# A change to a kernel

A Trainium2 kernel in raw Bass. Each change is traced through the code before it is run; then its result is given, and at the end why.

## The inputs

From the reference program:

~~~python
D_MODEL = 1024
BATCH = 1
SEQ = 256
DEPTH = 1
HEAD_DIM = 64
NSA_HEADS = 8
NSA_GROUPS = 2
NSA_REP = NSA_HEADS // NSA_GROUPS
CMP_BLOCK = 32
CMP_STRIDE = 16
CMP_HIDDEN = 256
SEL_BLOCK = 64
SEL_TOPK = 16
NSA_WINDOW = 512
NSA_QBLOCK = 128
SWA_HEADS = 8
SWA_KV_HEADS = 2
SWA_REP = SWA_HEADS // SWA_KV_HEADS
SWA_WINDOW = 128
SWA_QBLOCK = 128
D_FF = 4 * D_MODEL
NUM_BUCKETS = 32
MAX_DISTANCE = 1024
N_BIAS_HEADS = NSA_HEADS + SWA_HEADS
RMS_EPS = 1e-6
NSA_Q_DIM = NSA_HEADS * HEAD_DIM
NSA_KV_DIM = NSA_GROUPS * HEAD_DIM
SWA_Q_DIM = SWA_HEADS * HEAD_DIM
SWA_KV_DIM = SWA_KV_HEADS * HEAD_DIM
IN_SIZES = (NSA_Q_DIM,) + (NSA_KV_DIM,) * 6 + (3 * NSA_HEADS, SWA_Q_DIM, SWA_KV_DIM, SWA_KV_DIM, D_MODEL, D_MODEL)
IN_DIM = int(sum(IN_SIZES))
IN_OFFSETS = tuple(int(o) for o in np.cumsum(IN_SIZES)[:-1])
EPS = 1e-6
POOL_WINDOWS = (2, 4, 8, 16)
POOL_GROUPS = 4
POOL_WIDTH = D_MODEL // 2
POOL_GROUP_DIM = POOL_WIDTH // POOL_GROUPS
DN_HEADS = 8
CONV_WIDTH = 4
def setup_inputs(seed=0):
    out = dict(first_inputs(seed))
    for name, value in second_inputs(seed + 1).items():
        if name != "x":
            out[name + "_2"] = value
    return out
def setup_inputs(seed=0):
    import zlib
    import numpy as np
    out = dict(_drawn_inputs(seed))
    spreads = {}
    factors = {'attn_sinks': 6.288, 'dn_norm_w_2': 4.043, 'ffn_norm_w_2': 2.957}
    for name, (base, spread) in spreads.items():
        noise = np.random.default_rng([zlib.crc32(name.encode()), seed]).standard_normal(out[name].shape)
        drawn = base * np.exp(spread * noise) if base else spread * noise
        out[name] = jnp.asarray(drawn.astype(out[name].dtype))
    for name, factor in factors.items():
        out[name] = (out[name] * factor).astype(out[name].dtype)
    return out
~~~

## The kernel

This version passes the check below. Parts that the changes do not touch are left out, as marked.

~~~python
import math
import numpy as np
import concourse.bass as bass
from concourse import mybir
from concourse.alu_op_type import AluOpType as ALU
F32 = mybir.dt.float32
U32 = mybir.dt.uint32
ACT = mybir.ActivationFunctionType
AX = mybir.AxisListType.X
P = 128
SEQ = 256
TT = SEQ // P
D = 1024
KC = D // P
HEADS = 8
HD = 64
CMP_BLOCK, CMP_STRIDE = 32, 16
N_CMP = (SEQ - CMP_BLOCK) // CMP_STRIDE + 1
D_FF = 4 * D
EPS = 1e-6
MASKED = -1e30
BIAS_ROW = 384
POOL_WINDOWS = (2, 4, 8, 16)
CONV_TAPS = 4
CHUNK = 64
N_CHUNKS = SEQ // CHUNK
LEVELS = 6
UNITS = TT * HEADS
N_KEYS = 128
TOPK = 16
SLAB = 4096
RING = 3
GATHER = 8
_c = 0
CONST = {}
for _name, _n in (("ident", P), ("ones", P), ("tri", P), ("strict_neg", P), ("chunk_ones", P),
# ... lines 37 to 41 left out
N_CONST = _c
_c = 0
PARAM = {}
# ... lines 45 to 48 left out
    PARAM[_name] = (_c, _n)
    _c += _n
N_PARAM = _c
N_SLABS = 54
def t5_bucket_bounds():
    first = list(range(16))
    for b in range(16, 32):
        first.append(math.ceil(16 * 64 ** ((b - 16) / 16) - 1e-6))
    return first
def shape_constants():
    out = np.zeros((P, N_CONST), np.float32)
    def put(name, a):
        lo, n = CONST[name]
        out[:, lo:lo + n] = np.asarray(a, np.float32).reshape(-1, n)
    i, j = np.arange(P)[:, None], np.arange(P)[None, :]
    same = (i // CHUNK) == (j // CHUNK)
    put("ident", np.eye(P))
    put("ones", np.ones((P, P)))
    put("tri", same & (i <= j))
    put("strict_neg", -1.0 * (same & (i > j)))
    put("chunk_ones", same)
    put("levels", np.stack([(i >> (k + 1) == j >> (k + 1)) & ((i >> k) & 1 == 1) & ((j >> k) & 1 == 0)
                            for k in range(LEVELS)], 1).reshape(P, -1))
    n = np.arange(16)
    t = (np.arange(TT)[None, :, None] * P + np.arange(P)[:, None, None])
    seen = (n * CMP_STRIDE + CMP_BLOCK - 1 <= t) & (n < N_CMP)
    put("cmp_neg", np.where(seen, 0.0, MASKED).reshape(P, -1))
    put("cmp_keep", seen.reshape(P, -1))
    put("head_diag", (np.arange(P)[:, None] // 16) == np.arange(HEADS)[None, :])
    count = np.stack([1.0 / np.minimum(np.arange(1, 17), w) for w in POOL_WINDOWS])
    put("inv_count", np.broadcast_to(count.reshape(1, -1), (P, 4 * 16)))
    put("inv_window", np.broadcast_to(1.0 / np.array(POOL_WINDOWS), (P, 4)))
    put("eps", np.full((P, 1), EPS))
    put("eps_dk", np.full((P, 1), EPS * 128))
    put("neg_half", np.full((P, 16), -0.5))
    put("iota", np.broadcast_to(n, (P, 16)))
    hot = np.zeros((P, 2, BIAS_ROW), np.float32)
    dist = 255 - np.arange(BIAS_ROW)
    bucket = np.searchsorted(np.array(t5_bucket_bounds()), np.maximum(dist, 0), side="right") - 1
    for table, limit in enumerate((10 ** 6, 128)):
        ok = (dist >= 0) & (dist < limit)
        hot[bucket[ok], table, np.arange(BIAS_ROW)[ok]] = 1.0
        hot[32, table, ~ok] = 1.0
    put("buckets", hot)
    return out
def build(nc, x, consts, params, gains, weights, expert_down, expert_up, out):
    def sb(name, shape, dt=F32):
        return nc.alloc_sbuf_tensor(name, shape, dt)
    cst = sb("constants", [P, N_CONST])
    par = sb("parameters", [P, N_PARAM])
    ring = sb("weight_ring", [P, RING, SLAB])
    h_tok = sb("residual", [P, TT, D])
# ... lines 101 to 103 left out
    WORK = 30240
    work = sb("work", [P, WORK])
    small = sb("small", [P, 384])
    psum = nc.alloc_psum_tensor("psum", [P, 8, 512], F32)
    bias_dram = nc.dram_tensor("bias_rows_dram", [2, HEADS, P, BIAS_ROW], F32)
    def C(name):
        lo, n = CONST[name]
        return cst[:, lo:lo + n]
    def PR(name):
        lo, n = PARAM[name]
        return par[:, lo:lo + n]
    def view(tensor, lo, *dims):
        n = int(np.prod(dims))
        names = [f"d{i}" for i in range(len(dims))]
        v = tensor[:, lo:lo + n]
        if len(dims) == 1:
            return v
        return v.rearrange(f"p ({' '.join(names)}) -> p {' '.join(names)}",
                           **{a: s for a, s in zip(names[1:], dims[1:])})
    def bc(ap, shape, axis):
        return ap.unsqueeze(axis).to_broadcast(shape)
# ... lines 125 to 153 left out
    X = view(work, 0, UNITS, P)
    XT = view(work, 2048, UNITS, P)
# ... lines 156 to 180 left out
    xn = view(work, 0, TT, D)
    q_peer = view(work, 2048, 16, SEQ)
    key_scores = view(work, 6144, UNITS, 2, N_KEYS)
    up_tail = view(work, 10240, 4, D)
    y_acc = view(work, 14336, TT, D)
    dot_junk = view(work, 16384, D)
    normed3 = view(work, 17408, TT, D)
    routing = 19456
    left = view(work, routing, 2, N_KEYS)
    cand = view(work, routing + 256, 16, 16)
    cand_left = view(work, routing + 512, 256)
# ... lines 192 to 197 left out
    pos_i = view(work, routing + 1408, 2, 16).bitcast(U32)
    pos_f = view(work, routing + 1440, 2, 16)
    picked = view(work, routing + 1472, 2, 16)
    expert = view(work, routing + 1504, 2, 16).bitcast(U32)
    expert_later = view(work, routing + 1680, 2, 16).bitcast(U32)
    gate_e = view(work, routing + 1536, 3, 16)
    gate_s = view(work, routing + 1584, 3, 2)
    dots = view(work, routing + 1600, 2, 16)
    acts = view(work, routing + 1632, 2, 16)
    coef = view(work, routing + 1664, 2, 16)
    diags = view(work, routing + 1712, GATHER, P)
    ring_flat = ring[:, :, :].rearrange("p a b -> p (a b)")
    down_rows = view(ring_flat, 0, GATHER, D)
    def up_row(s):
        return ring_flat[:, (8 + s) * D:(9 + s) * D] if s < 4 else up_tail[:, s - 4, :]
    row_max = small[:, 0:8]
    neg_max = small[:, 8:16]
    denom = small[:, 16:24]
# ... lines 216 to 238 left out
    def S(name):
        if name not in sems:
            sems[name] = nc.alloc_semaphore(name)
        return sems[name]
    bank_full = [nc.alloc_semaphore(f"bank{b}_full") for b in range(8)]
    bank_free = [nc.alloc_semaphore(f"bank{b}_free") for b in range(8)]
    slab_in = [nc.alloc_semaphore(f"slab{r}_loaded") for r in range(RING)]
    down_in = [nc.alloc_semaphore(f"down_row{s}_loaded") for s in range(GATHER)]
    up_in = [nc.alloc_semaphore(f"up_row{s}_loaded") for s in range(GATHER)]
    filled = {}
    fills = [0] * 8
    slab_last = []
    def full(eng, name, bank=0):
        b, n = filled[name, bank]
        eng.wait_ge(bank_full[b], n)
        return psum[:, b, :]
    def freeing(eng):
        def free(ins, name, bank=0):
            b, n = filled[name, bank]
            ins.then_inc(bank_free[b], 1)
            eng.wait_ge(bank_free[b], n)
        return free
    signalled = {}
    def landed(eng, name):
        signalled[name] = signalled.get(name, 0) + 1
        eng.wait_ge(S(name), signalled[name])
    def drained(eng, name, bank=0):
        b, n = filled[name, bank]
        eng.wait_ge(bank_free[b], n)
    ATT = ((0, 1), (1, 1), (2, 1), (0, 0), (1, 0), (2, 0))
    def att_banks(t):
        return 4 if t else 2
    block = nc.Block()
    with block as block:
        @block.tensor
        def _(pe):
            next_bank = [0]
            slab_n = [0]
            def open_bank(name, i=0):
                b = next_bank[0]
                next_bank[0] = (b + 1) % 8
                if fills[b]:
                    pe.wait_ge(bank_free[b], fills[b])
                fills[b] += 1
                filled[name, i] = (b, fills[b])
                return psum[:, b, :]
            def close_bank(ins, name, i=0):
                ins.then_inc(bank_full[filled[name, i][0]], 1)
            def take_slab():
                n = slab_n[0]
                slab_n[0] += 1
                pe.wait_ge(slab_in[n % RING], 16 * (n // RING + 1))
                return ring[:, n % RING, :]
            def slab_read(name, i=0):
                slab_last.append(filled[name, i])
            def mm(o, l, r, start=True, stop=True):
                return nc.tensor.matmul(o, l, r, start=start, stop=stop)
            ident = C("ident")
            def transposes(name, src, n_banks=4):
                for i in range(n_banks):
                    ps = open_bank(name, i)
                    for a in range(2):
                        for t in range(TT):
                            c = 2 * i + a
                            ins = nc.tensor.transpose(ps[:, a * SEQ + t * P:a * SEQ + (t + 1) * P],
                                                      src[:, t, c * P:(c + 1) * P], ident)
                    close_bank(ins, name, i)
            def feature_major(name, moving, kcs, groups=4, last=True):
                w = take_slab().rearrange("p (k n) -> p k n", k=kcs)
                n_banks = (groups + 1) // 2
                for i in range(n_banks):
                    ps = open_bank(name, i)
                    for a in range(min(2, groups - 2 * i)):
                        f = (2 * i + a) * P
                        for k in range(kcs):
                            ins = mm(ps[:, a * SEQ:(a + 1) * SEQ], w[:, k, f:f + P], moving[:, k, :], k == 0, k == kcs - 1)
                    close_bank(ins, name, i)
                slab_read(name, n_banks - 1)
# ... lines 317 to 442 left out
            def up_proj(name, src, kcs):
                w = take_slab().rearrange("p (k n) -> p k n", k=kcs)
                for i in range(4):
                    ps = open_bank(name, i)
                    for a in range(2):
                        f = (2 * i + a) * P
                        for k in range(kcs):
                            ins = mm(ps[:, a * SEQ:(a + 1) * SEQ], w[:, k, f:f + P], src[:, k, :], k == 0, k == kcs - 1)
                    close_bank(ins, name, i)
                slab_read(name, 3)
# ... lines 453 to 499 left out
            def square_sums(s):
                pe.wait_ge(S("squares_ready"), s + 1)
                for i in range(2):
                    ps = open_bank(f"ssq{s}", i)
                    for a in range(2):
                        ins = mm(ps[:, a * SEQ:(a + 1) * SEQ], C("ones"), square_buf[:, s % 2, 2 * i + a, :])
                    close_bank(ins, f"ssq{s}", i)
# ... lines 507 to 653 left out
                drained(pe, "ffn_T", i)
            for s in range(4):
                feature_major(f"query{s}", uT, KC)
            keys = take_slab().rearrange("p (a n) -> p a n", n=N_KEYS)
            for s in range(4):
                for i in range(2):
                    drained(pe, f"query{s}", i)
            for t in range(TT):
                for i in range(4):
                    ps = open_bank(f"key_scores{t}", i)
                    for a in range(4):
                        hh = 4 * i + a
                        ins = mm(ps[:, a * P:(a + 1) * P], q_peer[:, hh, t * P:(t + 1) * P], keys[:, hh, :])
                    close_bank(ins, f"key_scores{t}", i)
            for t in range(TT):
                for i in range(4):
                    drained(pe, f"key_scores{t}", i)
            def up_step(n, par, first):
                if not first:
                    pe.wait_ge(S("y_added"), n - 1)
                for i in range(TOPK):
                    s = i % GATHER
                    pe.wait_ge(S("diag_ready"), n * TOPK + i + 1)
                    pe.wait_ge(up_in[s], n * 32 + (16 if i < GATHER else 32))
                    for half in range(2):
                        ins = mm(psum[:, 2 * par + half, :], diags[:, s, :], up_row(s)[:, half * 512:(half + 1) * 512],
                                 i == 0, i == TOPK - 1)
                    ins.then_inc(S("up_used"), 1)
            up_step(0, 0, True)
            up_step(1, 1, True)
            for m in range(1, 7):
                up_step(m * 2, 0, False)
                up_step(m * 2 + 1, 1, False)
            up_step(14, 0, False)
            up_step(15, 1, False)
        @block.vector
        def _(dve):
            free = freeing(dve)
            chained = [0]
            V = nc.vector
            def settle(ins):
                chained[0] += 1
                ins.then_inc(S("vector_chain"), 1)
                dve.wait_ge(S("vector_chain"), chained[0])
            def normalise(n, width, src, dst, gain=None):
                for t in range(TT):
                    last = V.tensor_tensor_reduce(out=sq_scratch(n), in0=src[:, t, :], in1=src[:, t, :], scale=1.0, scalar=0.0,
                                                  op0=ALU.mult, op1=ALU.add, accum_out=stat[:, 0, n, t:t + 1])
                    settle(last)
                V.tensor_scalar(stat[:, 1, n, 0:TT], stat[:, 0, n, 0:TT], 1.0 / width, EPS, ALU.mult, ALU.add)\
                    .then_inc(S("variance_ready"), 1)
                landed(dve, "variance_ready")
                dve.wait_ge(S("rstd_ready"), n + 1)
                for t in range(TT):
                    r = stat[:, 2, n, t:t + 1]
                    if gain is None:
                        last = V.tensor_scalar(dst[:, t, :], src[:, t, :], r, None, ALU.mult)
                    else:
                        last = V.scalar_tensor_tensor(out=dst[:, t, :], in0=src[:, t, :], scalar=r, in1=gain, op0=ALU.mult, op1=ALU.mult)
                return last
            def sq_scratch(n):
                return dot_junk if n >= 6 else (work[:, 28256:29280] if n == 4 else sq_junk)
            def drain_T(name, gain):
                g = PR(gain)
                for i in range(4):
                    ps = full(dve, name, i)
                    free(V.tensor_tensor(uT[:, 2 * i:2 * i + 2, :], ps.rearrange("p (a n) -> p a n", a=2),
                                         bc(g[:, 2 * i:2 * i + 2], [P, 2, SEQ], 2), ALU.mult), name, i)
# ... lines 722 to 895 left out
            def l2_scale(s):
                for i in range(2):
                    drained(dve, f"ssq{s}", i)
                settle(V.reciprocal(norm_buf, norm_buf))
                V.tensor_tensor(post[:, 4 * s:4 * s + 4, :], post[:, 4 * s:4 * s + 4, :], norm_buf, ALU.mult)\
                    .then_inc(S("normalised_ready"), 1)
                landed(dve, "normalised_ready")
# ... lines 903 to 984 left out
                V.tensor_tensor(XT[:, u, :], level_L[:, G % 2, :, :], bc(C("ident"), [P, 4, P], 1), ALU.add)
                ps = full(dve, "level0", G).rearrange("p (a n) -> p a n", a=4)
                free(V.tensor_tensor(X[:, u, :], ps, bc(C("ident"), [P, 4, P], 1), ALU.add), "level0", G)
# ... lines 988 to 1062 left out
                    free(V.tensor_tensor(hcol, ps, hcol, ALU.add), "mix_out", i)
                    drained(dve, "mix_out", i)
            dve.wait_ge(S("gains_loaded"), 32)
            normalise(6, D, h_tok, xn, gain_bc[:, 0, :]).then_inc(S("normed_ready"), 1)
            landed(dve, "normed_ready")
            def route(n, par, chain):
                for half in range(2):
                    values = key_scores_of(n, half)
                    chain(V.max(top_v[:, half, 0:8], values))
                    chain(V.match_replace(left[:, half, :], top_v[:, half, 0:8], values, -3e38))
                    chain(V.max(top_v[:, half, 8:16], left[:, half, :]))
                    V.max_index(top_i[:, half, 0:8], top_v[:, half, 0:8], values)
                    chain(V.max_index(top_i[:, half, 8:16], top_v[:, half, 8:16], left[:, half, :]))
                V.tensor_copy(top_f, top_i)
                chain(V.tensor_tensor(cand, bc(top_v[:, 0, :], [P, 16, 16], 2), bc(top_v[:, 1, :], [P, 16, 16], 1), ALU.add))
                cf = cand.rearrange("p a b -> p (a b)")
                chain(V.max(best_v[:, 0:8], cf))
                chain(V.match_replace(cand_left, best_v[:, 0:8], cf, -3e38))
                chain(V.max(best_v[:, 8:16], cand_left))
                V.max_index(best_pos[:, 0:8], best_v[:, 0:8], cf)
                chain(V.max_index(best_pos[:, 8:16], best_v[:, 8:16], cand_left))
                V.tensor_scalar(gate_e[:, par, :], best_v, best_v[:, 0:1], None, ALU.subtract)
                V.tensor_scalar(pos_i[:, 0, :], best_pos, 4, None, ALU.logical_shift_right)
                chain(V.tensor_scalar(pos_i[:, 1, :], best_pos, 15, None, ALU.bitwise_and))
                chain(V.tensor_copy(pos_f, pos_i))
                for half in range(2):
                    last = V.tensor_tensor(hot[:, half, :, :], bc(pos_f[:, half, :], [P, 16, 16], 2), bc(C("iota"), [P, 16, 16], 1), ALU.is_equal)
                chain(last)
                for half in range(2):
                    last = V.tensor_tensor(hot[:, half, :, :], hot[:, half, :, :], bc(top_f[:, half, :], [P, 16, 16], 1), ALU.mult)
                chain(last)
                chain(V.reduce_sum(picked, hot, AX))
                return V.scalar_tensor_tensor(out=expert[:, par, :], in0=picked[:, 0, :], scalar=float(N_KEYS), in1=picked[:, 1, :],
                                              op0=ALU.mult, op1=ALU.add)
            ks_flat = work[:, 6144:6144 + UNITS * 2 * N_KEYS]
            def key_scores_of(n, half):
                if isinstance(n, int):
                    return key_scores[:, n, half, :]
                return ks_flat[:, bass.ds(n * (2 * N_KEYS) + half * N_KEYS, N_KEYS)]
            def tile_rows(flat, t, lo, size):
                if isinstance(t, int):
                    return flat[:, t * D + lo:t * D + lo + size]
                return flat[:, bass.ds(t * D + lo, size)]
            xn_flat = work[:, 0:TT * D]
            y_flat = work[:, 14336:14336 + TT * D]
            for t in range(TT):
                for i in range(4):
                    drained(dve, f"key_scores{t}", i)
            settle(V.memset(y_flat, 0.0))
            class Chain:
                def __init__(self, sem, base):
                    self.sem, self.base, self.n = sem, base, 0
                def __call__(self, ins):
                    self.n += 1
                    ins.then_inc(self.sem, 1)
                    dve.wait_ge(self.sem, self.base + self.n)
            ROUTE_CHAIN = 18
            def do_route(n, par):
                chain = Chain(S("route_chain"), n * ROUTE_CHAIN)
                route(n, par, chain).then_inc(S("routed"), 1)
                landed(dve, "routed")
                assert chain.n == ROUTE_CHAIN, chain.n
            def do_dots(n, par, t):
                for i in range(TOPK):
                    s = i % GATHER
                    dve.wait_ge(down_in[s], n * 32 + (16 if i < GATHER else 32))
                    if i >= 1:
                        dve.wait_ge(S("dots_done"), n * TOPK + i)
                    V.tensor_tensor_reduce(out=dot_junk, in0=tile_rows(xn_flat, t, 0, D), in1=down_rows[:, s, :], scale=1.0, scalar=0.0,
                                           op0=ALU.mult, op1=ALU.add, accum_out=dots[:, par, i:i + 1]).then_inc(S("dots_done"), 1)
                    landed(dve, "dots_done")
            def do_coefs(n, par):
                chain = Chain(S("coef_chain"), n * 2)
                dve.wait_ge(S("gate_exp_ready"), n + 1)
                chain(V.reciprocal(gate_s[:, par, 1:2], gate_s[:, par, 0:1]))
                dve.wait_ge(S("gelu_ready"), n + 1)
                chain(V.tensor_scalar(acts[:, par, :], acts[:, par, :], gate_s[:, par, 1:2], None, ALU.mult))
                V.tensor_copy(expert_later[:, par, :], expert[:, par, :])
                V.tensor_tensor(coef[:, par, :], acts[:, par, :], gate_e[:, par, :], ALU.mult).then_inc(S("coef_ready"), 1)
                landed(dve, "coef_ready")
            def do_y(n, par, t):
                dve.wait_ge(S("up_used"), (n + 1) * TOPK)
                for half in range(2):
                    y = tile_rows(y_flat, t, half * 512, 512)
                    last = V.tensor_tensor(y, psum[:, 2 * par + half, :], y, ALU.add)
                last.then_inc(S("y_added"), 1)
                landed(dve, "y_added")
            do_route(0, 0)
            do_route(1, 1)
            do_dots(0, 0, 0)
            do_coefs(0, 0)
            def step(n, par, t_next, t_prev, first=False, routes=True, more=True):
                if routes:
                    do_route(n + 2, par)
                if not first:
                    do_y(n - 1, 1 - par, t_prev)
                if more:
                    do_dots(n + 1, 1 - par, t_next)
                    do_coefs(n + 1, 1 - par)
            step(0, 0, 0, 0, first=True)
            step(1, 1, 0, 0)
            for m in range(1, 7):
                step(m * 2, 0, m // 4, (m - 1) // 4)
                step(m * 2 + 1, 1, (m + 1) // 4, m // 4)
            step(14, 0, 1, 1, routes=False)
            step(15, 1, 1, 1, routes=False, more=False)
            do_y(15, 1, 1)
            dve.wait_ge(S("y_added"), UNITS)
            for t in range(TT):
                last = V.tensor_tensor(h_tok[:, t, :], h_tok[:, t, :], y_acc[:, t, :], ALU.add)
            settle(last)
            normalise(7, D, h_tok, normed3, gain_bc[:, 1, :]).then_inc(S("result_ready"), 1)
            landed(dve, "result_ready")
        @block.scalar
        def _(act):
            free = freeing(act)
            A = nc.scalar
            def copy(out_, in_, scale=1.0):
                return A.activation(out_, in_, ACT.Copy, scale=scale)
            act.dma_start(cst[:, :], consts).then_inc(S("constants_loaded"), 16)
            act.dma_start(par[:, :], params).then_inc(S("parameters_loaded"), 16)
            for table in range(2):
                if table:
# ... lines 1186 to 1220 left out
            def att_probs_T(n):
                for b in range(att_banks(ATT[n][1])):
                    ps = full(act, f"probs_T{n}", b)
                    free(copy(probs_T[:, b * 512:(b + 1) * 512], ps), f"probs_T{n}", b)
            def drain_gate(name, dst, s, func=ACT.Sigmoid):
                for i in range(2):
                    ps = full(act, name, i)
                    free(A.activation(dst[:, 4 * s + 2 * i:4 * s + 2 * i + 2, :].rearrange("p a n -> p (a n)"), ps, func), name, i)
# ... lines 1229 to 1283 left out
            def drain_qkv(s):
                for i in range(2):
                    ps = full(act, f"qkv{s}", i)
                    c = 4 * s + 2 * i
                    free(copy(pre[:, c:c + 2, 3:3 + SEQ], ps.rearrange("p (a n) -> p a n", a=2)), f"qkv{s}", i)
            def silu(s):
                act.wait_ge(S("conv_ready"), s + 1)
                a = post[:, 4 * s:4 * s + 4, :].rearrange("p a n -> p (a n)")
                A.activation(a, a, ACT.Silu).then_inc(S("silu_ready"), 1)
                landed(act, "silu_ready")
            def norms(s):
                if s:
                    act.wait_ge(S("normalised_ready"), s)
                for i in range(2):
                    ps = full(act, f"ssq{s}", i)
                    q = s >= 2
                    free(A.activation(norm_buf[:, 2 * i:2 * i + 2, :].rearrange("p a n -> p (a n)"), ps, ACT.Sqrt,
                                      bias=C("eps_dk") if q else C("eps"), scale=128.0 if q else 1.0), f"ssq{s}", i)
# ... lines 1302 to 1376 left out
            for i in range(4):
                ps = full(act, "ffn_T", i)
                free(copy(uT[:, 2 * i:2 * i + 2, :].rearrange("p a n -> p (a n)"), ps), "ffn_T", i)
            for s in range(4):
                for i in range(2):
                    ps = full(act, f"query{s}", i)
                    free(copy(q_peer[:, 4 * s + 2 * i:4 * s + 2 * i + 2, :].rearrange("p a n -> p (a n)"), ps), f"query{s}", i)
            for t in range(TT):
                for i in range(4):
                    ps = full(act, f"key_scores{t}", i)
                    a = key_scores[:, t * HEADS + 2 * i:t * HEADS + 2 * i + 2, :, :].rearrange("p u a n -> p (u a n)")
                    free(copy(a, ps), f"key_scores{t}", i)
            def gate_exp(n, par):
                act.wait_ge(S("routed"), n + 1)
                A.activation(gate_e[:, par, :], gate_e[:, par, :], ACT.Exp, accum_out=gate_s[:, par, 0:1]).then_inc(S("gate_exp_ready"), 1)
                landed(act, "gate_exp_ready")
            def gelu(n, par):
                act.wait_ge(S("dots_done"), (n + 1) * TOPK)
                A.activation(acts[:, par, :], dots[:, par, :], ACT.Gelu).then_inc(S("gelu_ready"), 1)
                landed(act, "gelu_ready")
            def diagonals(n, par, first=False):
                act.wait_ge(S("coef_ready"), n + 1)
                for i in range(TOPK):
                    if not first or i >= GATHER:
                        act.wait_ge(S("up_used"), n * TOPK + i - GATHER + 1)
                    A.activation(diags[:, i % GATHER, :], C("ident"), ACT.Copy, scale=coef[:, par, i:i + 1]).then_inc(S("diag_ready"), 1)
                    landed(act, "diag_ready")
            def step(n, par, first=False, routes=True, more=True):
                if routes:
                    gate_exp(n + 2, par)
                diagonals(n, par, first)
                if more:
                    gelu(n + 1, 1 - par)
            gate_exp(0, 0)
            gate_exp(1, 1)
            gelu(0, 0)
            step(0, 0, first=True)
            step(1, 1)
            for m in range(1, 7):
                step(m * 2, 0)
                step(m * 2 + 1, 1)
            step(14, 0, routes=False)
            step(15, 1, routes=False, more=False)
        @block.gpsimd
        def _(pool):
            free = freeing(pool)
            G_ = nc.gpsimd
            def rstd(n, width=TT):
                pool.wait_ge(S("variance_ready"), n + 1)
                G_.tensor_tensor(stat[:, 2, n, 0:width], stat[:, 1, n, 0:width], C("neg_half")[:, 0:width], ALU.pow)\
                    .then_inc(S("rstd_ready"), 1)
                landed(pool, "rstd_ready")
            pool.wait_ge(S("constants_loaded"), 16)
            for n in range(5):
                rstd(n)
            for s in range(4):
                pool.wait_ge(S("silu_ready"), s + 1)
                if s >= 2:
                    full(pool, f"ssq{s - 2}", 1)
# ... lines 1436 to 1464 left out
            rstd(6)
            def gather(table, dst, index, sem):
                G_.indirect_dma_start(out=dst, out_offset=None, in_=table,
                                      in_offset=bass.IndirectOffsetOnAxis(ap=index, axis=0)).then_inc(sem, 16)
            def down(n, par, i, first=False):
                if i == 0:
                    pool.wait_ge(S("routed"), n + 1)
                if not first or i >= GATHER:
                    pool.wait_ge(S("dots_done"), n * TOPK + i - GATHER + 1)
                gather(expert_down, down_rows[:, i % GATHER, :], expert[:, par, i:i + 1], down_in[i % GATHER])
            def up(n, par, i, first=False):
                if i == 0:
                    pool.wait_ge(S("coef_ready"), n + 1)
                if not first or i >= GATHER:
                    pool.wait_ge(S("up_used"), n * TOPK + i - GATHER + 1)
                gather(expert_up, up_row(i % GATHER), expert_later[:, par, i:i + 1], up_in[i % GATHER])
            def step(n, par, first=False, more=True):
                for i in range(TOPK):
                    up(n, par, i, first)
                    if more:
                        down(n + 1, 1 - par, i)
            for i in range(TOPK):
                down(0, 0, i, first=True)
            step(0, 0, first=True)
            step(1, 1)
            for m in range(1, 7):
                step(m * 2, 0)
                step(m * 2 + 1, 1)
            step(14, 0)
            step(15, 1, more=False)
            rstd(7)
        @block.sync
        def _(sp):
            sp.dma_start(h_tok[:, :, :], x.rearrange("(t p) d -> p t d", p=P)).then_inc(S("x_loaded"), 16)
            for n in range(N_SLABS):
                if n >= RING:
                    b, v = slab_last[n - RING]
                    if b == "mlp":
                        sp.wait_ge(S("mlp_out_slab_read"), v)
                    else:
                        sp.wait_ge(bank_full[b], v)
                sp.dma_start(ring[:, n % RING, :], weights[n]).then_inc(slab_in[n % RING], 16)
                if n == 3:
                    sp.dma_start(gain_bc[:, :, :], gains[0:2].unsqueeze(0).to_broadcast([P, 2, D])).then_inc(S("gains_loaded"), 16)
                if n == 40:
                    sp.wait_ge(S("residual_updated"), 2)
                    sp.dma_start(gain_bc[:, :, :], gains[2:4].unsqueeze(0).to_broadcast([P, 2, D])).then_inc(S("gains_loaded"), 16)
            sp.wait_ge(S("result_ready"), 1)
            sp.dma_start(out.rearrange("(t p) d -> p t d", p=P), normed3).then_inc(S("result_stored"), 16)
            sp.wait_ge(S("result_stored"), 16)
def lay_out(a):
    w1 = a["w_in"][0]
    w2 = a["w_in_2"][0]
    def slab(w, k=KC):
        w = np.pad(w, ((0, 0), (0, SLAB // k - w.shape[1])))
        return w.reshape(k, P, -1).transpose(1, 0, 2).reshape(P, -1)
# ... lines 1521 to 1524 left out
    slabs = [
        slab(paired(0)),
        slab(np.concatenate([at(768, 128), at(1024, 128), at(1816, 128)], 1)),
        slab(np.concatenate([at(896, 128), at(1152, 128), at(1944, 128), at(1280, 24)], 1)),
        slab(paired(1304)),
        slab(at(2072, 512)), slab(at(2584, 512)),
# ... lines 1531 to 1539 left out
    cols = [k0, k0 + 512, q0, q0 + 512, v0, v0 + 512, 0, z0, z0 + 512, ga0, ga0 + 512, gb0, gb0 + 512]
# ... lines 1541 to 1544 left out
    slabs += [slab(a["peer_w_query_2"][0][:, s * 512:(s + 1) * 512]) for s in range(4)]
    keys = np.stack([a["peer_keys_1_2"][0], a["peer_keys_2_2"][0]], 1)
    keys = keys.reshape(16, N_KEYS, P).transpose(2, 0, 1).reshape(P, -1)
    slabs.append(np.pad(keys, ((0, 0), (0, SLAB - keys.shape[1]))))
    assert len(slabs) == N_SLABS
    par = np.zeros((P, N_PARAM), np.float32)
    def put(name, v):
        lo, n = PARAM[name]
        v = np.asarray(v)
        par[:v.shape[0], lo:lo + n] = v.reshape(v.shape[0], n)
# ... lines 1555 to 1572 left out
    put("pool_w", a["pool_w_2"][0].transpose(1, 0, 2))
    gains = np.stack([a["norm_mix_post"][0], a["norm_mlp_post"][0], a["ffn_norm_w_2"][0], a["final_norm_w_2"]])
    return {
        "x": a["x"][0], "constants": shape_constants(), "parameters": par, "gains": gains, "weights": np.stack(slabs),
        "expert_down": a["peer_down_2"][0], "expert_up": a["peer_up_2"][0],
    }
def kernel(**inputs):
    import concourse.bacc as bacc
    from concourse.bass_utils import run_bass_kernel_spmd
    arrays = {k: np.ascontiguousarray(v) for k, v in lay_out({k: np.asarray(v) for k, v in inputs.items()}).items()}
    nc = bacc.Bacc("TRN2", target_bir_lowering=False, num_devices=1)
    args = [nc.dram_tensor(f"{name}_dram", v.shape, mybir.dt.from_np(v.dtype), kind="ExternalInput").ap()
            for name, v in arrays.items()]
    out = nc.dram_tensor("out_dram", (SEQ, D), F32, kind="ExternalOutput").ap()
    build(nc, *args, out)
    r = run_bass_kernel_spmd(nc, [{f"{name}_dram": v for name, v in arrays.items()}], core_ids=[0])
    return r.results[0]["out_dram"].reshape(1, SEQ, D)
~~~

## The check

Each version is built for the chip and then run in the instruction-level simulator with its race detector on. The run must end, and the outputs must be finite and agree with the reference within bounds. A version can fail by a data race, a semaphore race, a deadlock, NaN or inf, wrong values, a read of memory that it has not written, or a refusal by the build. The simulator fills memory that was never written with NaN and refuses most reads of bytes that still belong to an earlier tile.

## Change 1, to the kernel above

~~~diff
--- before.py
+++ after.py
@@ -49,7 +49,7 @@
     PARAM[_name] = (_c, _n)
     _c += _n
 N_PARAM = _c
-N_SLABS = 54
+N_SLABS = 53
 def t5_bucket_bounds():
     first = list(range(16))
     for b in range(16, 32):
@@ -91,7 +91,7 @@
         hot[32, table, ~ok] = 1.0
     put("buckets", hot)
     return out
-def build(nc, x, consts, params, gains, weights, expert_down, expert_up, out):
+def build(nc, x, consts, params, gains, weights, keys_in, expert_down, expert_up, out):
     def sb(name, shape, dt=F32):
         return nc.alloc_sbuf_tensor(name, shape, dt)
     cst = sb("constants", [P, N_CONST])
@@ -182,7 +182,7 @@
     q_peer = view(work, 2048, 16, SEQ)
     key_scores = view(work, 6144, UNITS, 2, N_KEYS)
     up_tail = view(work, 10240, 4, D)
-    y_acc = view(work, 14336, TT, D)
+    keys = view(work, 14336, 16, N_KEYS)
     dot_junk = view(work, 16384, D)
     normed3 = view(work, 17408, TT, D)
     routing = 19456
@@ -198,14 +198,13 @@
     pos_i = view(work, routing + 1408, 2, 16).bitcast(U32)
     pos_f = view(work, routing + 1440, 2, 16)
     picked = view(work, routing + 1472, 2, 16)
-    expert = view(work, routing + 1504, 2, 16).bitcast(U32)
-    expert_later = view(work, routing + 1680, 2, 16).bitcast(U32)
+    expert = view(work, routing + 1744, 4, 16).bitcast(U32)
     gate_e = view(work, routing + 1536, 3, 16)
     gate_s = view(work, routing + 1584, 3, 2)
     dots = view(work, routing + 1600, 2, 16)
     acts = view(work, routing + 1632, 2, 16)
     coef = view(work, routing + 1664, 2, 16)
-    diags = view(work, routing + 1712, GATHER, P)
+    diags = view(work, routing + 1824, GATHER, P)
     ring_flat = ring[:, :, :].rearrange("p a b -> p (a b)")
     down_rows = view(ring_flat, 0, GATHER, D)
     def up_row(s):
@@ -654,38 +653,30 @@
                 drained(pe, "ffn_T", i)
             for s in range(4):
                 feature_major(f"query{s}", uT, KC)
-            keys = take_slab().rearrange("p (a n) -> p a n", n=N_KEYS)
-            for s in range(4):
+                if s == 0:
+                    pe.wait_ge(S("keys_loaded"), 16)
                 for i in range(2):
                     drained(pe, f"query{s}", i)
+                for t in range(TT):
+                    ps = open_bank(f"key_scores{s}", t)
+                    for a in range(4):
+                        hh = 4 * s + a
+                        ins = mm(ps[:, a * P:(a + 1) * P], q_peer[:, hh, t * P:(t + 1) * P], keys[:, hh, :])
+                    close_bank(ins, f"key_scores{s}", t)
             for t in range(TT):
-                for i in range(4):
-                    ps = open_bank(f"key_scores{t}", i)
-                    for a in range(4):
-                        hh = 4 * i + a
-                        ins = mm(ps[:, a * P:(a + 1) * P], q_peer[:, hh, t * P:(t + 1) * P], keys[:, hh, :])
-                    close_bank(ins, f"key_scores{t}", i)
-            for t in range(TT):
-                for i in range(4):
-                    drained(pe, f"key_scores{t}", i)
-            def up_step(n, par, first):
-                if not first:
-                    pe.wait_ge(S("y_added"), n - 1)
+                for half in range(2):
+                    open_bank("y", 2 * t + half)
+            def up_step(n, t, first=False, last=False):
                 for i in range(TOPK):
                     s = i % GATHER
                     pe.wait_ge(S("diag_ready"), n * TOPK + i + 1)
                     pe.wait_ge(up_in[s], n * 32 + (16 if i < GATHER else 32))
                     for half in range(2):
-                        ins = mm(psum[:, 2 * par + half, :], diags[:, s, :], up_row(s)[:, half * 512:(half + 1) * 512],
-                                 i == 0, i == TOPK - 1)
+                        ins = mm(psum[:, filled["y", 2 * t + half][0], :], diags[:, s, :], up_row(s)[:, half * 512:(half + 1) * 512],
+                                 first and i == 0, last and i == TOPK - 1)
                     ins.then_inc(S("up_used"), 1)
-            up_step(0, 0, True)
-            up_step(1, 1, True)
-            for m in range(1, 7):
-                up_step(m * 2, 0, False)
-                up_step(m * 2 + 1, 1, False)
-            up_step(14, 0, False)
-            up_step(15, 1, False)
+            for n in range(UNITS):
+                up_step(n, n % 2, first=n < TT, last=n >= UNITS - TT)
         @block.vector
         def _(dve):
             free = freeing(dve)
@@ -1067,7 +1058,7 @@
             landed(dve, "normed_ready")
             def route(n, par, chain):
                 for half in range(2):
-                    values = key_scores_of(n, half)
+                    values = key_scores[:, n, half, :]
                     chain(V.max(top_v[:, half, 0:8], values))
                     chain(V.match_replace(left[:, half, :], top_v[:, half, 0:8], values, -3e38))
                     chain(V.max(top_v[:, half, 8:16], left[:, half, :]))
@@ -1092,23 +1083,8 @@
                     last = V.tensor_tensor(hot[:, half, :, :], hot[:, half, :, :], bc(top_f[:, half, :], [P, 16, 16], 1), ALU.mult)
                 chain(last)
                 chain(V.reduce_sum(picked, hot, AX))
-                return V.scalar_tensor_tensor(out=expert[:, par, :], in0=picked[:, 0, :], scalar=float(N_KEYS), in1=picked[:, 1, :],
+                return V.scalar_tensor_tensor(out=expert[:, n % 4, :], in0=picked[:, 0, :], scalar=float(N_KEYS), in1=picked[:, 1, :],
                                               op0=ALU.mult, op1=ALU.add)
-            ks_flat = work[:, 6144:6144 + UNITS * 2 * N_KEYS]
-            def key_scores_of(n, half):
-                if isinstance(n, int):
-                    return key_scores[:, n, half, :]
-                return ks_flat[:, bass.ds(n * (2 * N_KEYS) + half * N_KEYS, N_KEYS)]
-            def tile_rows(flat, t, lo, size):
-                if isinstance(t, int):
-                    return flat[:, t * D + lo:t * D + lo + size]
-                return flat[:, bass.ds(t * D + lo, size)]
-            xn_flat = work[:, 0:TT * D]
-            y_flat = work[:, 14336:14336 + TT * D]
-            for t in range(TT):
-                for i in range(4):
-                    drained(dve, f"key_scores{t}", i)
-            settle(V.memset(y_flat, 0.0))
             class Chain:
                 def __init__(self, sem, base):
                     self.sem, self.base, self.n = sem, base, 0
@@ -1119,6 +1095,7 @@
             ROUTE_CHAIN = 18
             def do_route(n, par):
                 chain = Chain(S("route_chain"), n * ROUTE_CHAIN)
+                drained(dve, f"key_scores{n // 4}", n % 2)
                 route(n, par, chain).then_inc(S("routed"), 1)
                 landed(dve, "routed")
                 assert chain.n == ROUTE_CHAIN, chain.n
@@ -1128,7 +1105,7 @@
                     dve.wait_ge(down_in[s], n * 32 + (16 if i < GATHER else 32))
                     if i >= 1:
                         dve.wait_ge(S("dots_done"), n * TOPK + i)
-                    V.tensor_tensor_reduce(out=dot_junk, in0=tile_rows(xn_flat, t, 0, D), in1=down_rows[:, s, :], scale=1.0, scalar=0.0,
+                    V.tensor_tensor_reduce(out=dot_junk, in0=xn[:, t, :], in1=down_rows[:, s, :], scale=1.0, scalar=0.0,
                                            op0=ALU.mult, op1=ALU.add, accum_out=dots[:, par, i:i + 1]).then_inc(S("dots_done"), 1)
                     landed(dve, "dots_done")
             def do_coefs(n, par):
@@ -1137,39 +1114,25 @@
                 chain(V.reciprocal(gate_s[:, par, 1:2], gate_s[:, par, 0:1]))
                 dve.wait_ge(S("gelu_ready"), n + 1)
                 chain(V.tensor_scalar(acts[:, par, :], acts[:, par, :], gate_s[:, par, 1:2], None, ALU.mult))
-                V.tensor_copy(expert_later[:, par, :], expert[:, par, :])
+                if n >= 2:
+                    dve.wait_ge(S("diag_ready"), (n - 1) * TOPK)
                 V.tensor_tensor(coef[:, par, :], acts[:, par, :], gate_e[:, par, :], ALU.mult).then_inc(S("coef_ready"), 1)
                 landed(dve, "coef_ready")
-            def do_y(n, par, t):
-                dve.wait_ge(S("up_used"), (n + 1) * TOPK)
-                for half in range(2):
-                    y = tile_rows(y_flat, t, half * 512, 512)
-                    last = V.tensor_tensor(y, psum[:, 2 * par + half, :], y, ALU.add)
-                last.then_inc(S("y_added"), 1)
-                landed(dve, "y_added")
             do_route(0, 0)
             do_route(1, 1)
             do_dots(0, 0, 0)
             do_coefs(0, 0)
-            def step(n, par, t_next, t_prev, first=False, routes=True, more=True):
-                if routes:
-                    do_route(n + 2, par)
-                if not first:
-                    do_y(n - 1, 1 - par, t_prev)
-                if more:
-                    do_dots(n + 1, 1 - par, t_next)
-                    do_coefs(n + 1, 1 - par)
-            step(0, 0, 0, 0, first=True)
-            step(1, 1, 0, 0)
-            for m in range(1, 7):
-                step(m * 2, 0, m // 4, (m - 1) // 4)
-                step(m * 2 + 1, 1, (m + 1) // 4, m // 4)
-            step(14, 0, 1, 1, routes=False)
-            step(15, 1, 1, 1, routes=False, more=False)
-            do_y(15, 1, 1)
-            dve.wait_ge(S("y_added"), UNITS)
+            for n in range(UNITS):
+                if n + 2 < UNITS:
+                    do_route(n + 2, n % 2)
+                if n + 1 < UNITS:
+                    do_dots(n + 1, (n + 1) % 2, (n + 1) % 2)
+                    do_coefs(n + 1, (n + 1) % 2)
+            dve.wait_ge(S("up_used"), UNITS * TOPK)
             for t in range(TT):
-                last = V.tensor_tensor(h_tok[:, t, :], h_tok[:, t, :], y_acc[:, t, :], ALU.add)
+                for half in range(2):
+                    cols = slice(half * 512, (half + 1) * 512)
+                    last = V.tensor_tensor(h_tok[:, t, cols], psum[:, filled["y", 2 * t + half][0], :], h_tok[:, t, cols], ALU.add)
             settle(last)
             normalise(7, D, h_tok, normed3, gain_bc[:, 1, :]).then_inc(S("result_ready"), 1)
             landed(dve, "result_ready")
@@ -1377,15 +1340,14 @@
             for i in range(4):
                 ps = full(act, "ffn_T", i)
                 free(copy(uT[:, 2 * i:2 * i + 2, :].rearrange("p a n -> p (a n)"), ps), "ffn_T", i)
-            for s in range(4):
+            scores_by_head = key_scores.rearrange("p (h t) a n -> p h t (a n)", t=TT)
+            def drain_query(s):
                 for i in range(2):
                     ps = full(act, f"query{s}", i)
                     free(copy(q_peer[:, 4 * s + 2 * i:4 * s + 2 * i + 2, :].rearrange("p a n -> p (a n)"), ps), f"query{s}", i)
-            for t in range(TT):
-                for i in range(4):
-                    ps = full(act, f"key_scores{t}", i)
-                    a = key_scores[:, t * HEADS + 2 * i:t * HEADS + 2 * i + 2, :, :].rearrange("p u a n -> p (u a n)")
-                    free(copy(a, ps), f"key_scores{t}", i)
+                for t in range(TT):
+                    ps = full(act, f"key_scores{s}", t)
+                    free(copy(scores_by_head[:, 2 * s:2 * s + 2, t, :], ps.rearrange("p (h n) -> p h n", h=2)), f"key_scores{s}", t)
             def gate_exp(n, par):
                 act.wait_ge(S("routed"), n + 1)
                 A.activation(gate_e[:, par, :], gate_e[:, par, :], ACT.Exp, accum_out=gate_s[:, par, 0:1]).then_inc(S("gate_exp_ready"), 1)
@@ -1401,22 +1363,19 @@
                         act.wait_ge(S("up_used"), n * TOPK + i - GATHER + 1)
                     A.activation(diags[:, i % GATHER, :], C("ident"), ACT.Copy, scale=coef[:, par, i:i + 1]).then_inc(S("diag_ready"), 1)
                     landed(act, "diag_ready")
-            def step(n, par, first=False, routes=True, more=True):
-                if routes:
-                    gate_exp(n + 2, par)
-                diagonals(n, par, first)
-                if more:
-                    gelu(n + 1, 1 - par)
+            drain_query(0)
+            drain_query(1)
             gate_exp(0, 0)
             gate_exp(1, 1)
+            drain_query(2)
             gelu(0, 0)
-            step(0, 0, first=True)
-            step(1, 1)
-            for m in range(1, 7):
-                step(m * 2, 0)
-                step(m * 2 + 1, 1)
-            step(14, 0, routes=False)
-            step(15, 1, routes=False, more=False)
+            drain_query(3)
+            for n in range(UNITS):
+                if n + 2 < UNITS:
+                    gate_exp(n + 2, n % 2)
+                diagonals(n, n % 2, n == 0)
+                if n + 1 < UNITS:
+                    gelu(n + 1, (n + 1) % 2)
         @block.gpsimd
         def _(pool):
             free = freeing(pool)
@@ -1466,37 +1425,32 @@
             def gather(table, dst, index, sem):
                 G_.indirect_dma_start(out=dst, out_offset=None, in_=table,
                                       in_offset=bass.IndirectOffsetOnAxis(ap=index, axis=0)).then_inc(sem, 16)
-            def down(n, par, i, first=False):
+            def down(n, i):
                 if i == 0:
                     pool.wait_ge(S("routed"), n + 1)
-                if not first or i >= GATHER:
+                if n or i >= GATHER:
                     pool.wait_ge(S("dots_done"), n * TOPK + i - GATHER + 1)
-                gather(expert_down, down_rows[:, i % GATHER, :], expert[:, par, i:i + 1], down_in[i % GATHER])
-            def up(n, par, i, first=False):
-                if i == 0:
-                    pool.wait_ge(S("coef_ready"), n + 1)
-                if not first or i >= GATHER:
+                gather(expert_down, down_rows[:, i % GATHER, :], expert[:, n % 4, i:i + 1], down_in[i % GATHER])
+            def up(n, i):
+                if n or i >= GATHER:
                     pool.wait_ge(S("up_used"), n * TOPK + i - GATHER + 1)
-                gather(expert_up, up_row(i % GATHER), expert_later[:, par, i:i + 1], up_in[i % GATHER])
-            def step(n, par, first=False, more=True):
+                gather(expert_up, up_row(i % GATHER), expert[:, n % 4, i:i + 1], up_in[i % GATHER])
+            for i in range(TOPK):
+                down(0, i)
+            for n in range(UNITS):
                 for i in range(TOPK):
-                    up(n, par, i, first)
-                    if more:
-                        down(n + 1, 1 - par, i)
-            for i in range(TOPK):
-                down(0, 0, i, first=True)
-            step(0, 0, first=True)
-            step(1, 1)
-            for m in range(1, 7):
-                step(m * 2, 0)
-                step(m * 2 + 1, 1)
-            step(14, 0)
-            step(15, 1, more=False)
+                    up(n, i)
+                    if n + 1 < UNITS:
+                        down(n + 1, i)
             rstd(7)
         @block.sync
         def _(sp):
             sp.dma_start(h_tok[:, :, :], x.rearrange("(t p) d -> p t d", p=P)).then_inc(S("x_loaded"), 16)
             for n in range(N_SLABS):
+                if n == N_SLABS - 2:
+                    b, v = filled["mix_out", 3]
+                    sp.wait_ge(bank_full[b], v)
+                    sp.dma_start(keys, keys_in.rearrange("p (a n) -> p a n", n=N_KEYS)).then_inc(S("keys_loaded"), 16)
                 if n >= RING:
                     b, v = slab_last[n - RING]
                     if b == "mlp":
@@ -1545,7 +1499,6 @@
     slabs += [slab(a["peer_w_query_2"][0][:, s * 512:(s + 1) * 512]) for s in range(4)]
     keys = np.stack([a["peer_keys_1_2"][0], a["peer_keys_2_2"][0]], 1)
     keys = keys.reshape(16, N_KEYS, P).transpose(2, 0, 1).reshape(P, -1)
-    slabs.append(np.pad(keys, ((0, 0), (0, SLAB - keys.shape[1]))))
     assert len(slabs) == N_SLABS
     par = np.zeros((P, N_PARAM), np.float32)
     def put(name, v):
@@ -1573,7 +1526,7 @@
     put("pool_w", a["pool_w_2"][0].transpose(1, 0, 2))
     gains = np.stack([a["norm_mix_post"][0], a["norm_mlp_post"][0], a["ffn_norm_w_2"][0], a["final_norm_w_2"]])
     return {
-        "x": a["x"][0], "constants": shape_constants(), "parameters": par, "gains": gains, "weights": np.stack(slabs),
+        "x": a["x"][0], "constants": shape_constants(), "parameters": par, "gains": gains, "weights": np.stack(slabs), "keys": keys,
         "expert_down": a["peer_down_2"][0], "expert_up": a["peer_up_2"][0],
     }
 def kernel(**inputs):
~~~

### Trace

1. Hunks in order.
- `N_SLABS` goes 54 -> 53; `build` gains `keys_in`.
- `y_acc` leaves work 14336..16384 and `keys` takes those columns.
- `expert` moves to routing+1744 with four slots, `expert_later` goes, and `diags` moves to routing+1824.
- PE: each query group is followed by its key scores (`key_scores{s}`, banks t=0,1). Four banks "y" are opened, and `up_step` accumulates across units.
- DVE: `do_route` waits on one key-score bank. The memset, `do_y` and `y_added` go, `do_coefs` waits on `diag_ready`, and the tail adds PSUM to `h_tok`.
- ACT: `drain_query(s)` is interleaved with `gate_exp` and `gelu`.
- Pool: `up` loses its `coef_ready` wait, and the index is `expert[:, n % 4]`.
- SP: a DMA into `keys` after `mix_out` bank 3. Host: keys become a separate input.

2. Slab count. The old list ended with four query slabs and then keys, 54 in all, so keys was slab 53 and the queries are 49, 50, 51, 52. Now 53 slabs end with query3 = 52. The ring slot is n % 3: query0 (49) slot 1, query1 (50) slot 2, query2 (51) slot 0, query3 (52) slot 1. `take_slab` is called once fewer, and the old keys slab had no `slab_read`. Counts agree.

3. Keys load. SP runs the DMA at n = 51 after `bank_full` of `mix_out` 3, and PE waits `keys_loaded` 16 before the first score matmul. `filled["mix_out", 3]` exists because the tensor block is traced earlier. Do earlier users of work 14336..16384 end by then? The views in that area are partly left out, so this cannot be settled. `dot_junk` starts at 16384, so normalise(6) does not touch it. The DMA shape is [P,16,128] on both sides.

4. Score layout. `mm` for s covers hh = 4s..4s+3, i.e. heads 2s and 2s+1 with two halves. ACT writes `scores_by_head[:, 2s:2s+2, t]`, unit 2*head + t. Route n waits on `key_scores{n // 4}`, bank n % 2: n=0 -> s0,t0; n=5 -> head 2, s1,t1; n=15 -> head 7, s3,t1. `do_dots(n+1, ..., (n+1) % 2)` uses xn tile t = unit parity. Consistent.

5. PSUM. The four "y" banks are opened after the scores, each waiting `bank_free`. Units 0 and 1 start with `first and i == 0` in different bank pairs; units 14 and 15 stop. By the Trainium skill's PSUM page, start clears the bits over a bank, and each bank holds one group, so units 2..15 accumulate. The tail waits `up_used` 256 and each add has one PSUM input. Sound.

6. Small buffers. `expert` spans routing+1744..1808 and `diags` routing+1824..2848, so they do not overlap each other. Neighbours beyond may be in left-out lines.
Slot reuse: route(n+2) writes slot (n+2) % 4, last read by up(n-2). DVE reaches it after dots(n), whose last gather down(n,15) is queued after up(n-1,15), which waited `up_used` (n-1)*16+8. That exceeds the 16(n-1) marking all of unit n-2, and PE counted those after `up_in`. Closed.
`coef[par]` for n is rewritten after `diag_ready` (n-1)*16, i.e. diagonals of n-2 done. Closed.

7. Waits removed with the memset. Previously DVE ran `drained(dve, f"key_scores{t}", i)` for all eight banks before any dot, but after `do_route` was defined and before `do_route(0, 0)` was called, so `routed` = 1 implied that every query and score matmul had finished. What did that protect? `down_rows = view(ring_flat, 0, GATHER, D)` covers ring columns 0..8192, i.e. slots 0 and 1 whole, and `up_row(0..3)` covers slot 2.

8. Follow the new order. DVE's `do_route(0, 0)` waits only `bank_free` for `key_scores0` bank 0. That bank needs query0 (slab 49) only. It then increments `routed` to 1. Pool: `down(0, 0)` waits `routed` >= 1; for i < 8 and n = 0 nothing else is waited for. Eight gathers go to `down_rows[:, 0..7]`: rows 0..3 fill slot 0, rows 4..7 fill slot 1.

9. Who owns those slots then? Slot 0 holds slab 51 for query2, slot 1 slab 52 for query3. SP issues slab 52 after query0's last bank is full, and nothing links its landing to Pool. PE reads slab 51 in `feature_major("query2", ...)` after query1 and its scores. Is some other edge hiding? Pool's earlier wait is rstd(6), on a normalise before the queries. DVE's wait covers bank `key_scores0` only, and a `bank_free` of that bank carries no fact about queries 2 or 3.

10. Is the reverse order forced, making it worse? ACT runs `drain_query(0)`, `drain_query(1)`, `gate_exp(0, 0)`, `gate_exp(1, 1)`, then `drain_query(2)`. `gate_exp(1)` waits `routed` >= 2. PE needs `drained(pe, "query2", i)` before `key_scores2`, and that precedes query3. So query3 reads slot 1 only after `routed` is 2, while the gathers into slot 1 were permitted from `routed` 1. The overwrite of slab 52 before or during its read is therefore unguarded on every schedule, and query3 would probably see expert rows.

11. Slot 2: `up(0, 0)` has only the issue order behind down(0,15), which waited `dots_done` 8. Nothing there names query1 as finished by itself. However `gelu` and diagonals do not gate it either. DVE reaches dots(0) after route(1), which needs only `key_scores0`. So slab 50 in slot 2 has the same missing edge.

12. Deadlock check: PE at query3 needs ACT's `drain_query(2)`, which needs routes 0 and 1, which need only s = 0. `gelu(0,0)` before `drain_query(3)` waits `dots_done` 16, whose gathers need `routed` 1 and dots. Route 2 and later wait on s = 0 or beyond, with no cycle found.

13. Weighing: the gathers into ring slots 0 and 1 have no ordering against PE's reads of slabs 51 and 52 or against the slab 52 load. Wrong values would follow as well, but the detector meets the unordered accesses first. The forecast is a data race on `weight_ring`.

Verdict before the run: it fails with a data race (chance of passing: 4 in 100).

### Result

The version failed with a data race.

~~~text
RaceCondition: Single-core race (core 0)
WRITE(weight_ring) without proper synchronization with prior op WRITE(weight_ring) that updates slab0_loaded to 288, but this WRITE only waited on slab0_loaded >= 272. Both are SDMA packets (numbered per (queue, engine) ring, over the whole run, in the order their producers registered them): prior is packets on HWDGE queue of SP (qSPDynamicHW) engines 0,1,2,3,4,5,6,7,8,9,10,11,12,13,14,15 (#55 on engine 0); current is packets on SWDGE queue 0 (qPoolDynamic) engines 0,1,2,3,4,5,6,7,8,9,10,11,12,13,14,15 (#0 on engine 0): different DMA queues, and nothing but a waited semaphore orders packets ac [cut]
Prior Instruction I-10804 :  SP DMACopy wait:S[bank6_full]>=37 out=[dt.float32@weight_ring_set:[[12288, 128], [1, 4096]]] in=[dt.float32@weights_dram_set+26738688:[[4096, 128], [1, 4096]]] queue=qSPDynamicHW mode=Copy oob_is_err=True cce_op=AluOpType.bypass single_packet=False ant_dge_precooked=True  update:S[slab0_loaded]+=16
Current Instruction I-8648 :  PL DMACopy out=[dt.float32@weight_ring_set:[[12288, 128], [1, 1024]]] in=[dt.float32@expert_down_dram_set:[[1024, 16384], [1, 1024]], dt.uint32@work_set+21200:[[30240, 128], [1, 1]], R[Pool_last_index_8646]] queue=qPoolDynamic mode=Copy oob_is_err=True cce_op=AluOpType.bypass single_packet=False ant_dge_precooked=False  update:S[down_row0_loaded]+=16
~~~

## Trying a fix

Steps 8 to 11 found the missing order on the ring slots; in the reported pair slab 51's load, raising `slab0_loaded` to 288, is unordered before the gather `down(0, 0)`, which knows only 272. The cut message names slot 0. One Pool wait for `query3`'s last bank covers all three slots, because PE reads the slabs in order.

~~~diff
--- before.py
+++ after.py
@@ -1436,4 +1436,5 @@
                     pool.wait_ge(S("up_used"), n * TOPK + i - GATHER + 1)
                 gather(expert_up, up_row(i % GATHER), expert[:, n % 4, i:i + 1], up_in[i % GATHER])
+            full(pool, "query3", 1)
             for i in range(TOPK):
                 down(0, i)
~~~

A full `query3` bank 1 means that PE has waited for slabs 50, 51 and 52 and finished reading them, so the gathers may overwrite all three slots. No cycle appears: `query3` needs `drain_query(2)`, which precedes `gelu(0, 0)` and needs only routes 0 and 1. That bank is not filled again. What remains is the columns of `keys`, `expert` and `diags`, whose earlier users are partly left out. A pass is likely. Chance of passing: 84 in 100.

The patched version passed the check.

The pass confirms that the added order closes the reported fault and that the kept layout runs clean in the simulator; the patched version was not run on a chip. The patch cures the fault. It orders somewhat more than slot 0 needs: `down(0, 0)` to `down(0, 3)` fill slot 0 and need only `query2`, but now wait for `query3` as well. The wait also mends the gathers of `up_row(0)` to `up_row(3)` in slot 2.

## Why change 1 failed

The Trainium skill's DMA page decides it: between writes of DMAs on different queues the order has to come from a waited completion semaphore, and here no chain of waits led from the slab's load to the gather. In the starting kernel the eight `drained(dve, f"key_scores{t}", i)` waits ahead of `do_route(0, 0)` implied that all query slabs had been read. A chip would be exposed too, since `query3` reads slot 1 only after `routed` is 2 while gathers into it may start at 1 (not run).

The trace in hindsight. Steps 7 to 9 decided it, and they hold except for one detail of step 7: the eight drains stand before `do_route` is defined, not after it. They still ran ahead of `do_route(0, 0)`, so the conclusion holds.

Step 13 named the reads of slabs 51 and 52 and the load of slab 52; the reported pair has the load of slab 51, which it did not list. Step 11's second fault, over slab 50 in slot 2, holds. Step 3, on earlier users of the `keys` columns, and step 6's neighbours rested on left-out lines. The patched version keeps those places and passes, so the check has no objection to them.

To carry over. When a wait for a whole phase is split so that a consumer starts early, list every buffer that the consumer, or a DMA that it releases, writes over, and check that the remaining waits, directly or through a chain, cover each of that phase's loads into it and reads from it, here the ring slots of the query slabs still to come.
